# Scheduling and synchronisation of the mLSTM decay matrices across ScalarE, GpSimd and VectorE

A Trainium2 kernel in raw Bass, reviewed for correctness before it was run.

## The reference

~~~python
import math
import jax
import jax.numpy as jnp
from jax import lax
import numpy as np
D_MODEL = 1024
BATCH = 1
SEQ = 128
DEPTH = 2
DEC_BATCH = 1
DEC_SEQ = 512
PAST_LEN = 128
GRID_W = 64
NA_HEADS = 8
NA_HEAD_DIM = 64
NA_WIN_H = 8
NA_WIN_W = 16
ML_HEADS = 4
ML_HEAD_DIM = 128
ML_CHUNK = 128
CONV_WIDTH = 3
D_FF = 2816
N_MOD = 9
EPS = 1e-6
ATTN_QBLOCK = 128
N_AB = (DEPTH + 1) // 2
N_C = DEPTH // 2
NA_WIDTH = NA_HEADS * NA_HEAD_DIM
ML_WIDTH = ML_HEADS * ML_HEAD_DIM
AB_IN = 3 * NA_WIDTH + 4 * ML_WIDTH + 4 * ML_HEADS
AB_OUT = NA_WIDTH + ML_WIDTH
AB_SPLITS = (NA_WIDTH, 2 * NA_WIDTH, 3 * NA_WIDTH, 3 * NA_WIDTH + ML_WIDTH, 3 * NA_WIDTH + 2 * ML_WIDTH, 3 * NA_WIDTH + 3 * ML_WIDTH, 3 * NA_WIDTH + 4 * ML_WIDTH)
SC_WIDTH = D_MODEL
kernel_name = 'hybrid_dit_natten_mlstm_shortconv_step'
def rmsnorm(x, g):
    xf = x.astype(jnp.float32)
    y = xf * lax.rsqrt(jnp.mean(xf * xf, axis=-1, keepdims=True) + EPS)
    return (y * g.astype(jnp.float32)).astype(x.dtype)
def modulation(cond, w, b):
    m = jax.nn.silu(cond) @ w + b
    return m.reshape(cond.shape[0], 1, N_MOD, D_MODEL)
def modulate_in(x, g_pre, mod, j):
    return rmsnorm(x, g_pre) * (1.0 + mod[:, :, 3 * j + 1]) + mod[:, :, 3 * j]
def gated_residual(x, out, g_post, mod, j, weight):
    return x + weight * mod[:, :, 3 * j + 2] * rmsnorm(out, g_post)
def swiglu(h, w13, w2):
    a, g = jnp.split(h @ w13, 2, axis=-1)
    return (jax.nn.silu(g) * a) @ w2
def ffn_sublayer(x, mod, j, g_pre, g_post, w13, w2):
    h = modulate_in(x, g_pre, mod, j)
    return gated_residual(x, swiglu(h, w13, w2), g_post, mod, j, 0.5)
def split_heads(t, n_heads, head_dim):
    B, L, _ = t.shape
    return t.reshape(B, L, n_heads, head_dim).transpose(0, 2, 1, 3)
def merge_heads(t):
    B, H, L, dh = t.shape
    return t.transpose(0, 2, 1, 3).reshape(B, L, H * dh)
def dwconv_centred(u, w, b):
    L = u.shape[1]
    pad = CONV_WIDTH // 2
    up = jnp.pad(u, ((0, 0), (pad, pad), (0, 0)))
    y = b
    for i in range(CONV_WIDTH):
        y = y + up[:, i:i + L] * w[i]
    return y
def shortconv_mixer(h, w_in, conv_w, conv_b, w_out):
    gb, gc, xin = jnp.split(h @ w_in, 3, axis=-1)
    return (gb * dwconv_centred(gc * xin, conv_w, conv_b)) @ w_out
def context_attention(q, k, v):
    B, H, Lc, dh = q.shape
    nb = Lc // ATTN_QBLOCK
    scale = dh ** -0.5
    qb = jnp.moveaxis(q.reshape(B, H, nb, ATTN_QBLOCK, dh), 2, 0)
    def block(qblk):
        s = jnp.einsum('bhqd,bhkd->bhqk', qblk, k).astype(jnp.float32) * scale
        p = jax.nn.softmax(s, axis=-1).astype(v.dtype)
        return jnp.einsum('bhqk,bhkd->bhqd', p, v)
    o = lax.map(block, qb)
    return jnp.moveaxis(o, 0, 2).reshape(B, H, Lc, dh)
def na_latent(q, k, v, k_ctx, v_ctx, rpb):
    B, L, _ = q.shape
    R = L // GRID_W
    kh = min(NA_WIN_H, R)
    scale = NA_HEAD_DIM ** -0.5
    grid = lambda t: t.reshape(B, R, GRID_W, NA_HEADS, NA_HEAD_DIM).transpose(0, 3, 1, 2, 4)
    qg, kg, vg = grid(q), grid(k), grid(v)
    rows = jnp.arange(R)
    cols = jnp.arange(GRID_W)
    rs = jnp.clip(rows - kh // 2, 0, R - kh)
    cs = jnp.clip(cols - NA_WIN_W // 2, 0, GRID_W - NA_WIN_W)
    row_idx = rs[:, None] + jnp.arange(kh)[None, :]
    k_rows = kg[:, :, row_idx]
    v_rows = vg[:, :, row_idx]
    s_loc = jnp.einsum('bhrcd,bhrjwd->bhrcjw', qg, k_rows).astype(jnp.float32) * scale
    col_in = (cols[None, :] >= cs[:, None]) & (cols[None, :] < cs[:, None] + NA_WIN_W)
    dr = row_idx - rows[:, None] + (NA_WIN_H - 1)
    dc = jnp.clip(cols[None, :] - cols[:, None], -(NA_WIN_W - 1), NA_WIN_W - 1) + (NA_WIN_W - 1)
    bias = rpb[:, dr[:, None, :, None], dc[None, :, None, :]].astype(jnp.float32)
    s_loc = jnp.where(col_in[None, None, None, :, None, :], s_loc + bias[None], -jnp.inf)
    s_ctx = jnp.einsum('bhrcd,bhsd->bhrcs', qg, k_ctx).astype(jnp.float32) * scale
    n_loc = kh * GRID_W
    s_all = jnp.concatenate([s_loc.reshape(B, NA_HEADS, R, GRID_W, n_loc), s_ctx], axis=-1)
    p = jax.nn.softmax(s_all, axis=-1).astype(v.dtype)
    p_loc = p[..., :n_loc].reshape(B, NA_HEADS, R, GRID_W, kh, GRID_W)
    p_ctx = p[..., n_loc:]
    out = jnp.einsum('bhrcjw,bhrjwd->bhrcd', p_loc, v_rows) + jnp.einsum('bhrcs,bhsd->bhrcd', p_ctx, v_ctx)
    return out.transpose(0, 2, 3, 1, 4).reshape(B, L, NA_WIDTH)
def mlstm_scan(q, k, v, log_i, log_f, C0, n0, m0):
    B, H, L, dh = q.shape
    nc = L // ML_CHUNK
    chunks = lambda t: jnp.moveaxis(t.reshape((B, H, nc, ML_CHUNK) + t.shape[3:]), 2, 0)
    tril = jnp.tril(jnp.ones((ML_CHUNK, ML_CHUNK), dtype=bool))
    def step(carry, inp):
        C, n, m = carry
        qb, kb, vb, ib, fb = inp
        bcum = jnp.cumsum(fb, axis=-1)
        a = bcum + m[..., None]
        Dm = jnp.where(tril, bcum[..., :, None] - bcum[..., None, :] + ib[..., None, :], -jnp.inf)
        m_t = jnp.maximum(a, jnp.max(Dm, axis=-1))
        w_inter = jnp.exp(a - m_t)
        Wd = jnp.exp(Dm - m_t[..., None])
        s = jnp.einsum('bhtd,bhsd->bhts', qb, kb) * Wd
        num = w_inter[..., None] * jnp.einsum('bhtd,bhde->bhte', qb, C) + jnp.einsum('bhts,bhse->bhte', s, vb)
        den = w_inter * jnp.einsum('bhtd,bhd->bht', qb, n) + jnp.sum(s, axis=-1)
        h = num / jnp.maximum(jnp.abs(den), jnp.exp(-m_t))[..., None]
        w_last = Wd[..., -1, :]
        wi_last = w_inter[..., -1]
        C_new = wi_last[..., None, None] * C + jnp.einsum('bhs,bhsd,bhse->bhde', w_last, kb, vb)
        n_new = wi_last[..., None] * n + jnp.einsum('bhs,bhsd->bhd', w_last, kb)
        return (C_new, n_new, m_t[..., -1]), h
    (C, n, m), hs = lax.scan(step, (C0, n0, m0), (chunks(q), chunks(k), chunks(v), chunks(log_i), chunks(log_f)))
    h = jnp.moveaxis(hs, 0, 2).reshape(B, H, L, dh)
    return h, C, n, m
def mlstm_mixer(q, k, v, o, gates, gate_b, hnorm, C0, n0, m0):
    B, L, _ = q.shape
    dt = q.dtype
    f32 = jnp.float32
    qh = split_heads(q.astype(f32), ML_HEADS, ML_HEAD_DIM)
    kh = split_heads(k.astype(f32), ML_HEADS, ML_HEAD_DIM) * (ML_HEAD_DIM ** -0.5)
    vh = split_heads(v.astype(f32), ML_HEADS, ML_HEAD_DIM)
    g = (gates.astype(f32).reshape(B, L, 4, ML_HEADS) + gate_b.astype(f32)).transpose(2, 0, 3, 1)
    C0, n0, m0 = C0.astype(f32), n0.astype(f32), m0.astype(f32)
    h_f, Cf, nf, mf = mlstm_scan(qh, kh, vh, g[0], jax.nn.log_sigmoid(g[1]), C0[:, 0], n0[:, 0], m0[:, 0])
    flip = lambda t: jnp.flip(t, axis=2)
    h_b, Cb, nb, mb = mlstm_scan(flip(qh), flip(kh), flip(vh), flip(g[2]), flip(jax.nn.log_sigmoid(g[3])), C0[:, 1], n0[:, 1], m0[:, 1])
    h = (h_f + flip(h_b)).transpose(0, 2, 1, 3)
    h = rmsnorm(h, hnorm.reshape(ML_HEADS, ML_HEAD_DIM)).reshape(B, L, ML_WIDTH)
    out = (jax.nn.sigmoid(o.astype(f32)) * h).astype(dt)
    return out, jnp.stack([Cf, Cb], axis=1), jnp.stack([nf, nb], axis=1), jnp.stack([mf, mb], axis=1)
def ab_mixer_context(h, w_in, w_out, gate_b, hnorm):
    B = h.shape[0]
    qa, ka, va, qm, km, vm, om, gates = jnp.split(h @ w_in, AB_SPLITS, axis=-1)
    k_h = split_heads(ka, NA_HEADS, NA_HEAD_DIM)
    v_h = split_heads(va, NA_HEADS, NA_HEAD_DIM)
    a_out = merge_heads(context_attention(split_heads(qa, NA_HEADS, NA_HEAD_DIM), k_h, v_h))
    C0 = jnp.zeros((B, 2, ML_HEADS, ML_HEAD_DIM, ML_HEAD_DIM), jnp.float32)
    n0 = jnp.zeros((B, 2, ML_HEADS, ML_HEAD_DIM), jnp.float32)
    m0 = jnp.zeros((B, 2, ML_HEADS), jnp.float32)
    m_out, C, n, m = mlstm_mixer(qm, km, vm, om, gates, gate_b, hnorm, C0, n0, m0)
    out = jnp.concatenate([a_out, m_out], axis=-1) @ w_out
    return out, k_h, v_h, C, n, m
def ab_mixer_latent(h, k_ctx, v_ctx, C0, n0, m0, w_in, w_out, rpb, gate_b, hnorm):
    qa, ka, va, qm, km, vm, om, gates = jnp.split(h @ w_in, AB_SPLITS, axis=-1)
    a_out = na_latent(qa, ka, va, k_ctx, v_ctx, rpb)
    m_out, _, _, _ = mlstm_mixer(qm, km, vm, om, gates, gate_b, hnorm, C0, n0, m0)
    return jnp.concatenate([a_out, m_out], axis=-1) @ w_out
def setup_inputs(seed: int = 0) -> dict:
    key = jax.random.key(seed)
    ks = jax.random.split(key, 24)
    f32 = jnp.float32
    D = D_MODEL
    nrm = lambda k, shape, s: jax.random.normal(k, shape, f32) * s
    ig_b = nrm(ks[17], (N_AB, 2, 1, ML_HEADS), 0.1)
    fg_b = 3.0 + 3.0 * jax.random.uniform(ks[18], (N_AB, 2, 1, ML_HEADS), f32)
    return {
        'x_prompt': nrm(ks[0], (BATCH, SEQ, D), 1.0),
        'x_sample': nrm(ks[1], (DEC_BATCH, DEC_SEQ, D), 1.0),
        'cache_k': nrm(ks[2], (DEC_BATCH, N_AB, NA_HEADS, PAST_LEN, NA_HEAD_DIM), 1.0),
        'cache_v': nrm(ks[3], (DEC_BATCH, N_AB, NA_HEADS, PAST_LEN, NA_HEAD_DIM), 1.0),
        'state_C': nrm(ks[4], (DEC_BATCH, N_AB, 2, ML_HEADS, ML_HEAD_DIM, ML_HEAD_DIM), 0.3),
        'state_n': nrm(ks[5], (DEC_BATCH, N_AB, 2, ML_HEADS, ML_HEAD_DIM), 0.3),
        'state_m': nrm(ks[6], (DEC_BATCH, N_AB, 2, ML_HEADS), 1.0),
        'c': nrm(ks[7], (DEC_BATCH, D), 1.0),
        'c_ctx': nrm(ks[8], (D,), 1.0),
        'ada_w': nrm(ks[9], (DEPTH, D, N_MOD * D), 0.5 * D ** -0.5),
        'ada_b': nrm(ks[10], (DEPTH, N_MOD * D), 0.1),
        'norm_g': 1.0 + nrm(ks[11], (DEPTH, 3, 2, D), 0.05),
        'ffn_w13': nrm(ks[12], (DEPTH, 2, D, 2 * D_FF), D ** -0.5),
        'ffn_w2': nrm(ks[13], (DEPTH, 2, D_FF, D), D_FF ** -0.5),
        'ab_w_in': nrm(ks[14], (N_AB, D, AB_IN), D ** -0.5),
        'ab_w_out': nrm(ks[15], (N_AB, AB_OUT, D), AB_OUT ** -0.5),
        'na_rpb': nrm(ks[16], (N_AB, NA_HEADS, 2 * NA_WIN_H - 1, 2 * NA_WIN_W - 1), 0.1),
        'ml_gate_b': jnp.concatenate([ig_b, fg_b], axis=2).reshape(N_AB, 4, ML_HEADS),
        'ml_hnorm': 1.0 + nrm(ks[19], (N_AB, ML_WIDTH), 0.05),
        'sc_w_in': nrm(ks[20], (N_C, D, 3 * SC_WIDTH), D ** -0.5),
        'sc_conv_w': nrm(ks[21], (N_C, CONV_WIDTH, SC_WIDTH), CONV_WIDTH ** -0.5),
        'sc_conv_b': nrm(ks[22], (N_C, SC_WIDTH), 0.02),
        'sc_w_out': nrm(ks[23], (N_C, SC_WIDTH, D), SC_WIDTH ** -0.5),
    }
def reference(x_prompt, x_sample, cache_k, cache_v, state_C, state_n, state_m, c, c_ctx,
              ada_w, ada_b, norm_g, ffn_w13, ffn_w2, ab_w_in, ab_w_out, na_rpb, ml_gate_b, ml_hnorm,
              sc_w_in, sc_conv_w, sc_conv_b, sc_w_out):
    y_p, y_s = x_prompt, x_sample
    new_k, new_v, new_C, new_n, new_m = [], [], [], [], []
    for l in range(DEPTH):
        mod_p = modulation(c_ctx[None, :], ada_w[l], ada_b[l])
        mod_s = modulation(c, ada_w[l], ada_b[l])
        g = norm_g[l]
        y_p = ffn_sublayer(y_p, mod_p, 0, g[0, 0], g[0, 1], ffn_w13[l, 0], ffn_w2[l, 0])
        y_s = ffn_sublayer(y_s, mod_s, 0, g[0, 0], g[0, 1], ffn_w13[l, 0], ffn_w2[l, 0])
        h_p = modulate_in(y_p, g[1, 0], mod_p, 1)
        h_s = modulate_in(y_s, g[1, 0], mod_s, 1)
        j = l // 2
        if l % 2 == 0:
            out_p, k_c, v_c, C_c, n_c, m_c = ab_mixer_context(h_p, ab_w_in[j], ab_w_out[j], ml_gate_b[j], ml_hnorm[j])
            new_k.append(k_c)
            new_v.append(v_c)
            new_C.append(C_c)
            new_n.append(n_c)
            new_m.append(m_c)
            out_s = ab_mixer_latent(h_s, cache_k[:, j], cache_v[:, j], state_C[:, j], state_n[:, j], state_m[:, j],
                                    ab_w_in[j], ab_w_out[j], na_rpb[j], ml_gate_b[j], ml_hnorm[j])
        else:
            out_p = shortconv_mixer(h_p, sc_w_in[j], sc_conv_w[j], sc_conv_b[j], sc_w_out[j])
            out_s = shortconv_mixer(h_s, sc_w_in[j], sc_conv_w[j], sc_conv_b[j], sc_w_out[j])
        y_p = gated_residual(y_p, out_p, g[1, 1], mod_p, 1, 1.0)
        y_s = gated_residual(y_s, out_s, g[1, 1], mod_s, 1, 1.0)
        y_p = ffn_sublayer(y_p, mod_p, 2, g[2, 0], g[2, 1], ffn_w13[l, 1], ffn_w2[l, 1])
        y_s = ffn_sublayer(y_s, mod_s, 2, g[2, 0], g[2, 1], ffn_w13[l, 1], ffn_w2[l, 1])
    new_cache_k = jnp.stack(new_k, axis=1)
    new_cache_v = jnp.stack(new_v, axis=1)
    new_state_C = jnp.stack(new_C, axis=1)
    new_state_n = jnp.stack(new_n, axis=1)
    new_state_m = jnp.stack(new_m, axis=1)
    return (y_p, y_s, new_cache_k, new_cache_v, new_state_C, new_state_n, new_state_m)
_drawn_inputs = setup_inputs
def setup_inputs(seed=0):
    import zlib
    import numpy as np
    out = dict(_drawn_inputs(seed))
    spreads = {}
    factors = {'na_rpb': 37.588, 'ml_hnorm': 15.331, 'sc_conv_b': 8.0, 'cache_k': 6.852, 'cache_v': 5.73}
    for name, (base, spread) in spreads.items():
        noise = np.random.default_rng([zlib.crc32(name.encode()), seed]).standard_normal(out[name].shape)
        drawn = base * np.exp(spread * noise) if base else spread * noise
        out[name] = jnp.asarray(drawn.astype(out[name].dtype))
    for name, factor in factors.items():
        out[name] = (out[name] * factor).astype(out[name].dtype)
    return out
~~~

## The kernel before

This version failed with a data race:

~~~text
RaceCondition: Single-core race (core 0)
WRITE(decay0_152) without proper synchronization with prior op READ(decay0_152) which is Pool instruction #101, but this WRITE is only synchronized with Pool instructions through #99.
Prior Instruction I-12462 :  PL TensorTensor wait:S[tr_evac]>=8 out=[dt.float32@v_weighted_175_set:[[1032, 128], [1, 516]]] in=[dt.float32@vm_tok_137_set:[[2580, 128], [1, 516]], dt.float32@decay0_152_set+127:[[512, 128], [128, 4], [0, 129]]] op=AluOpType.mult  update:S[ml_vw]++1
Current Instruction I-12468 :  PL TensorTensor wait:S[ml_st]>=1 out=[dt.float32@decay0_152_set:[[512, 128], [1, 512]]] in=[dt.float32@M_spread4_164_set:[[512, 128], [1, 512]], dt.float32@mlmask_62_set:[[256, 128], [0, 4], [1, 128]]] op=AluOpType.add  update:S[ml_x]++1
~~~

Parts that the change does not touch are left out, as marked.

~~~python
from contextlib import ExitStack, contextmanager
import concourse.bass as bass
from concourse import mybir
F32 = mybir.dt.float32
F32R = mybir.dt.float32r
ALU = mybir.AluOpType
ACT = mybir.ActivationFunctionType
AX = mybir.AxisListType
P = 128
D = 1024
LAT, CTX = 512, 128
TOK = LAT + CTX
NT = TOK // P
CT = LAT // P
KD = D // P
HT = TOK // 2
FF = 2816
HF = FF // P // 2
NMOD = 9 * D
MODW = 512
PRO = 2 * D // MODW
JW = 256
SQ = 32
JB = JW // SQ
JOBS_MAX = 14
EPS = 1e-6
NAH, NAD = 8, 64
MLH, MLD = 4, 128
GRID_W, ROWS = 64, LAT // 64
WIN_H, WIN_W = 8, 16
DR, DC = 2 * WIN_H - 1, 2 * WIN_W - 1
PADW = 64
QW, KW = 16, 32
K0 = (0, 8, 24, 32)
KIND = (0, 1, 1, 2)
XS = (16, 8, 0)
XW = 48
NLOC = ROWS * KW
NS = NLOC + CTX
BIG = 1e30
AB_IN = 3 * NAH * NAD + 4 * MLH * MLD + 4 * MLH
NG = 4 * MLH
UNITS = ([("qa", j) for j in range(4)] + [("g", 0)] + [("ka", j) for j in range(4)] + [("va", j) for j in range(4)]
         + [(k, j) for j in range(4) for k in ("km", "qm")] + [(k, j) for j in range(4) for k in ("vm", "om")])
COL = {"qa": 0, "ka": 512, "va": 1024, "qm": 1536, "km": 2048, "vm": 2560, "om": 3072, "g": 3584}
SLOT = {"qa": 0, "ka": 4, "va": 16, "qm": 8, "km": 12, "vm": 16, "om": 16}
NU, NA0 = len(UNITS), 15
SLICES = ((0, 1), (2, 3), (4, 5), (6, 7))
LAG = 2
SUBS = ["ffn", "ab", "ffn", "ffn", "sc", "ffn"]
HELD = {HF: HF - 4, KD: KD - 4}
FFN_IN, FFN_OUT = 2 * HF, 2 * HF
AB_UNITS = (AB_IN - NG) // P
AB_OUT = 2 * KD
SC_IN, SC_OUT = 3 * KD, 2 * KD
COUNT = {"ffn": 2 * (FFN_IN + FFN_OUT) - HELD[HF], "ab": AB_UNITS + 1 + AB_OUT - HELD[KD], "sc": SC_IN + SC_OUT - HELD[KD]}
JOBS = {0: (0, 2 * D, (HF, HF), (3, 3)), 2: (1, 0, (HF, HF), (1, 1)), 3: (1, 6 * D, (HF, 0), (1, 0))}
for _s, _cols in ((0, NMOD - 2 * D), (2, 6 * D), (3, 3 * D)):
    assert (sum(JOBS[_s][2]) + sum(JOBS[_s][3])) * JW == _cols
LATE = (3, 0)
UB = [sum(COUNT[k] for k in SUBS[:s]) for s in range(len(SUBS) + 1)]
# ... lines 62 to 94 left out
def build(nc, x_prompt, x_sample, cache_k, cache_v, state_C, state_n, state_m, c, c_ctx, ada_w,
# ... lines 96 to 99 left out
    with ctx:
        sb = lambda name, shape, dt=F32: ctx.enter_context(nc.sbuf_tensor(name, shape, dt))
        sem = lambda name: ctx.enter_context(nc.semaphore(name))
# ... lines 103 to 117 left out
        X = take("x", [P, NT, D])
# ... lines 119 to 124 left out
        G = take("gate", [P, 2, D])
# ... lines 126 to 189 left out
        FT = at("featT", [P, 20, TOK], arena)
# ... lines 191 to 198 left out
        PT = at("probsT", [P, 2, NS], a3)
# ... lines 200 to 222 left out
        half = KD // 2 * TOK * 4
        Wx = [at(f"decay{q}", [P, MLH, P], z) for q, z in enumerate((a1 + 12288, a1 + 14336, hh + half, hh + half + 2048))]
        wi = at("w_inter", [P, 2, MLH, P], hh + half + 4096)
        htmp = at("h_tmp", [P, MLH, MLD], hh + half + 8192)
# ... lines 227 to 238 left out
        PS = ctx.enter_context(nc.psum_tensor("psum", [P, 8, 512], F32))
        pair = lambda b: PS[:, b:b + 2, :]
        IN = [pair(0), pair(2)]
        IN_V = [IN[p][:, :, 0:HT] for p in range(2)]
        flat = lambda ap: ap.rearrange("p a b -> p (a b)")
        turned = lambda b: flat(pair(b)).rearrange("p (k t) -> p k t", t=P)
        TR = lambda s, t: turned((6, 0, 6, 6, 4)[t] if s else (6, 4)[t % 2])
        MODSUM = 7
        OUT = [[4, 5, 6, 7, 0], [1, 2, 3, 4, 5]]
        halves = lambda ap: ap.rearrange("p (a b) -> p a b", a=2)
        modd = nc.dram_tensor("modulation", (2, 2, NMOD), F32, kind="Internal").ap()
        mrowd = nc.dram_tensor("M_rows_kept", (2, MLH, TOK), F32, kind="Internal").ap()
        biasd = nc.dram_tensor("bias_rep", (NAH * DR, QW, PADW), F32, kind="Internal").ap()
# ... lines 252 to 291 left out
        m_spread = [sem(f"m_spread{q}") for q in range(10)]
        ml_x, ml_w, ml_wi, ml_qk, ml_st, ml_qs, ml_vw, ml_num, ml_c, ml_h, ml_cs = (sem(n) for n in (
            "ml_x", "ml_w", "ml_wi", "ml_qk", "ml_st", "ml_qs", "ml_vw", "ml_num", "ml_c", "ml_h", "ml_cs"))
        ones_ok, st_out = sem("ones_ok"), sem("st_out")
        h_ssq_ok, h_r_ok, h_n_ok, hT2_done, hT2_evac = (sem(n) for n in (
# ... lines 297 to 300 left out
        for s, kind in enumerate(SUBS):
# ... lines 302 to 328 left out
            plan.append(ph)
        held_use = lambda s, i: sum(1 for q in range(s + 1) if plan[q][-1]["held"] > i)
        def inv(ph, n):
            first = ph["nin"] + ((n - ph["nin"]) % 2)
            return ph["iv"][n % 2] + (n - first) // 2 + 1
        def out_units(ph):
            K, H = ph["k"], ph["held"]
            return [(d, k) for d in range(2) for k in range(K) if not (d == 1 and k < H)]
        LOAD_HELD = {HF: (3, 6, 9, 9, 10, 10, 11), KD: (3, 4, 5, 6)}
        SPLIT_HELD = {HF: (5, 8, 11, 11, 12, 12, 13), KD: (6, 7, 8, 9)}
        AB_SPLIT = 6
        def held_at(ph, u):
            return [i for i in range(ph["held"]) if LOAD_HELD[ph["k"]][i] == u]
        HM = lambda s, t: (NT + 1) * (s - 1) + t + 1
        short = lambda s: plan[s][-1]["k"] == KD
        gated = lambda s, t: NT * sum(1 for q in range(s) if not short(q)) + t + 1
        early = lambda s: plan[s - 1][-1]["k"] == HF
        half_of = lambda u: slice(4 * (u // 2 % 2), 4 * (u // 2 % 2) + 4)
        OR = lambda ph, d, t: (ph["oe"] // NT + d) * (NT - 1) + t + 1
        OUT_LAST = lambda s: s + 1
        CB = 8
# ... lines 350 to 354 left out
        TURNED = {u: i + 1 for i, u in enumerate(turned_units)}
# ... lines 356 to 358 left out
        NI = NAH // 2 * NT
# ... lines 360 to 367 left out
        ML_STEPS = [(0, 0), (1, 3), (0, 1), (1, 2), (0, 2), (1, 1), (0, 3), (1, 0), (0, CT), (1, CT)]
# ... lines 369 to 375 left out
        def _(sp):
# ... lines 377 to 413 left out
            def load_bias(ph):
                J = ph["jobs"] + ph["late"]
# ... lines 416 to 418 left out
            def store_rows(ph):
                J = ph["jobs"] + ph["late"]
# ... lines 421 to 476 left out
            for s, kind in enumerate(SUBS):
                l, f = s // 3, s % 3 // 2
                for ph in plan[s]:
# ... lines 480 to 498 left out
                    else:
# ... lines 500 to 557 left out
                        for p in range(2):
                            sp.wait_ge(na_ok[p], NI)
                        for q, (dr, cc) in enumerate(ML_STEPS):
                            if q == 3:
                                sp.wait_ge(pe_unit, n)
# ... lines 563 to 569 left out
                        sp.wait_ge(st_out, 16 * 6)
                        sp.wait_ge(ml_h, len(ML_STEPS))
                        sp.wait_ge(mod_stored, 32)
                        load_gate(s)
# ... lines 574 to 581 left out
        def _(pe):
# ... lines 583 to 605 left out
            def sum_jobs(ph):
                J = ph["jobs"] + ph["late"]
# ... lines 608 to 682 left out
            def out_phase(s, ph, a_hi, a_lo, turns=None):
# ... lines 684 to 696 left out
                def bank_free(d, t):
                    if d == 0:
# ... lines 699 to 703 left out
                        if ph.get("ab"):
                            if t == NT - 1:
                                pe.wait_ge(ml_st, 8)
                            elif t < 2:
                                pe.wait_ge(ml_h, len(ML_STEPS))
                            else:
                                pe.wait_ge(ml_cs, len(NEEDS_STATE))
                    else:
                        if t == 0:
# ... lines 713 to 757 left out
            def mixing(ph):
# ... lines 759 to 877 left out
                def products(q):
                    dr, cc = ML_STEPS[q]
                    if q == 0:
                        pe.wait_ge(in_evac[0], ph["iv_end"][0])
# ... lines 882 to 889 left out
                def back(q):
                    dr, cc = ML_STEPS[q]
                    inter = cc < CT
                    pe.wait_ge(ml_st, q + 1)
# ... lines 894 to 907 left out
                    last.then_inc(ml_num, 1)
                    if q in NEEDS_STATE:
                        j = NEEDS_STATE.index(q)
                        pe.wait_ge(ml_vw, j + 1)
                        if j:
                            pe.wait_ge(ml_cs, j)
# ... lines 914 to 917 left out
                products(1)
                for q in range(len(ML_STEPS)):
                    if q + 2 in SCORE_STEPS:
                        products(q + 2)
                    back(q)
            def turn_heads(heads):
                if heads[0] == 0:
                    pe.wait_ge(h_n_ok, NT)
                    pe.wait_ge(ml_x, len(ML_STEPS))
                    pe.wait_ge(ml_wi, len(ML_STEPS))
                    pe.wait_ge(ml_st, len(ML_STEPS))
                    for h in range(MLH):
                        nc.tensor.transpose(PS[:, 3, h * P:(h + 1) * P], hsum[:, CT, h, :], ident[:])
# ... lines 931 to 936 left out
            ACT_HI, ACT_LO = lambda k: act_hi[:, k, :], lambda k: act_lo[:, k, :]
# ... lines 938 to 962 left out
        def _(act):
            A = nc.scalar.activation
# ... lines 965 to 1092 left out
                        if not (first(i) and r == 0):
                            split(nb + r + 1, i, 6, shape="out" if fin else None)
                        if r % 3 == 0:
                            act.wait_ge(pe_unit, nb + r + 1 + i * 6)
                            if r == 0:
                                act.wait_ge(act_ready, ph["ar"] + i * 2)
                            else:
                                act.wait_ge(act_ready, ph["ar"] + 1 + i * 2)
                            A(halves(sg[:]), IN_V[(nb + r) % 2], ACT.Copy).then_inc(in_evac[(nb + r) % 2], 1)
                body(0, False)
                with act.Fori(1, KD // 2 - 1) as i:
                    body(i, False)
                body(KD // 2 - 1, True)
            def mixing(ph):
                nb = ph["nin"]
                def evac_unit(u):
                    kind, j = UNITS[u]
                    n = nb + u
                    p = n % 2
                    act.wait_ge(pe_unit, n + 1)
                    if kind == "g":
                        A(halves(graw[:]), IN_V[p][0:NG], ACT.Copy).then_inc(in_evac[p], 1)
                        return
                    if kind == "qm":
                        act.wait_ge(col_done, 1)
                    if kind == "km":
                        act.wait_ge(r_mp, 1)
                        act.wait_ge(r_em, 1)
                        act.wait_ge(st_out, 32)
                    if kind == "vm":
                        act.wait_ge(v_done, 9)
                    if kind == "om":
                        act.wait_ge(tr_done, TURNED[u - 1])
                    scale = {"qa": NAD ** -0.5, "km": MLD ** -0.5}.get(kind)
                    kw = {} if scale is None else {"scale": scale}
                    o_ = FT[:, feat(u), :]
                    if kind in ("qa", "ka", "va"):
                        rows = lambda h, r0, r1: IN_V[p][:, h, (r0 - 5 * h) * GRID_W:(r1 - 5 * h) * GRID_W].rearrange("p (r b c) -> p r b c", r=r1 - r0, c=CB)
                        if kind == "qa":
                            A(by_query(o_)[:, 0:5], rows(0, 0, 5), ACT.Copy, **kw)
                            A(by_query(o_)[:, 5:8], rows(1, 5, 8), ACT.Copy, **kw)
                        else:
                            A(by_key(o_)[:, 0], rows(0, 0, 4), ACT.Copy, **kw)
                            A(by_key(o_)[:, 1, 0], rows(0, 4, 5)[:, 0], ACT.Copy, **kw)
                            A(by_key(o_)[:, 1, 1:4], rows(1, 5, 8), ACT.Copy, **kw)
                        A(o_[:, LAT:TOK], IN_V[p][:, 1, LAT - HT:HT], ACT.Copy, **kw).then_inc(in_evac[p], 1)
                        return
                    A(halves(o_), IN_V[p], ACT.Copy, **kw).then_inc(in_evac[p], 1)
                def probs(p, n):
                    act.wait_ge(na_nm[p], n + 1)
                    cols = slice(0 if head_tile(p, n)[1] < CT else NLOC, NS)
                    A(Sb[:, p, cols], Sb[:, p, cols], ACT.Exp, scale=-1.0, bias=small[:, p:p + 1],
                      accum_out=small[:, 8 + p:9 + p]).then_inc(na_p[p], 1)
                def keep_turned(p, n):
                    act.wait_ge(na_t[p], n + 1)
                    if n:
                        act.wait_ge(na_o[p], n)
                    cols = slice(0 if head_tile(p, n)[1] < CT else NLOC, NS)
                    A(PT[:, p, cols], PS[:, 6 + p, cols], ACT.Copy).then_inc(na_pt[p], 1)
                def attend(m, b):
                    if m is None:
                        return
                    if b == 0:
                        for p, n in streams(m - 1):
                            keep_turned(p, n)
                        for p, n in streams(m):
                            probs(p, n)
                    if head_pair(m, b) is not None:
                        attention_hi(head_pair(m, b))
                def values(i):
                    act.wait_ge(v_done, i + 1)
                    act.wait_ge(M_moved, 16)
                    act.wait_ge(col_done, 1)
                    A(va[:, i, :], PS[:, 4 + i % 4, :], ACT.Copy).then_inc(v_evac, 1)
                def attention_hi(k):
                    for p in range(2):
                        act.wait_ge(na_ok[p], NT * (k + 1))
                    src = flat(atok[:, k % 2])
                    o_ = mix[:, 0, 0, k, :]
                    A(o_[:, 0:LAT].rearrange("p (r b c) -> p b r c", r=ROWS, c=CB), src[:, 0:LAT].rearrange("p (b r c) -> p b r c", r=ROWS, c=CB), ACT.Copy)
                    A(o_[:, LAT:TOK], src[:, LAT:TOK], ACT.Copy).then_inc(aT_hi, 1)
                def log_forget():
                    act.wait_ge(g_rows, 1)
                    fg = grow[:, 1::2, :]
                    A(mrw[:], fg, ACT.Abs).then_inc(r_abs, 1)
                    act.wait_ge(r_abs, 1)
                    A(mrw[:], mrw[:], ACT.Exp, scale=-1.0).then_inc(r_exp, 1)
                    act.wait_ge(r_exp, 1)
                    A(mrw[:], mrw[:], ACT.Ln, bias=1.0).then_inc(r_ln, 1)
                def decay(q):
                    dr, cc = ML_STEPS[q]
                    act.wait_ge(ml_x, q + 1)
                    act.wait_ge(col_ok, 2)
                    for h in range(MLH):
                        last = A(Wx[q % 4][:, h, :], Wx[q % 4][:, h, :], ACT.Exp, scale=-1.0, bias=ecol[:, 0, dr, cc, h:h + 1])
                    last.then_inc(ml_w, 1)
                for u in range(NU):
                    if u and u != 7:
                        split(nb + u + 1, shape="gates" if u + 1 < NU and UNITS[u + 1][0] == "g" else "out" if u + 1 == NU else None)
                    if u in (13, 14):
                        values(4 * (u - 13) + 1)
                        values(4 * (u - 13) + 3)
                    for z in range(len(SLICES) - 1):
                        attend(*slot(u, z))
                    if u == NU - 1:
                        decay(0)
                        decay(1)
                    evac_unit(u)
                    attend(*slot(u, len(SLICES) - 1))
                    if u == 6:
                        split(nb + u + 2)
                        log_forget()
                    if u == 9:
                        act.wait_ge(r_m, 1)
                        A(emrow[:], mrw[:], ACT.Exp, scale=-1.0).then_inc(r_em, 1)
                    if u == 10:
                        act.wait_ge(kc_done, 1)
                        A(kcT[:].rearrange("p a b -> p (a b)"), PS[:, 6, :], ACT.Copy).then_inc(kc_evac, 1)
                whole = [z[1] for q, z in enumerate(ML_STEPS) if z[1] in [y[1] for y in ML_STEPS[:q]]]
                whole_at = [q for q, z in enumerate(ML_STEPS) if z[1] in [y[1] for y in ML_STEPS[:q]]]
                def head_squares(n):
                    act.wait_ge(ml_h, whole_at[n] + 1)
                    if n:
                        act.wait_ge(h_ssq_ok, n)
                    c4 = whole[n] * MLH
                    for h in range(MLH):
                        last = A(htmp[:, h, :], hsum[:, whole[n], h, :], ACT.Square, accum_out=hssq[:, c4 + h:c4 + h + 1])
                    last.then_inc(h_ssq_ok, 1)
                for q, (dr, cc) in enumerate(ML_STEPS):
                    if q >= 2:
                        decay(q)
                    if q >= 2:
                        act.wait_ge(ml_qs, min(q - 1, 8))
                        act.wait_ge(ml_cs, sum(1 for z in NEEDS_STATE if z < q - 1))
                    for h in range(MLH):
                        last = A(wi[:, q % 2, h, :], Mb[q][:, h, :], ACT.Exp, scale=-1.0, bias=mpb[:, h, dr, cc:cc + 1])
                    last.then_inc(ml_wi, 1)
                    if q - 2 in whole_at:
                        head_squares(whole_at.index(q - 2))
                    if q in (1, 3, 5):
                        split(ph["nout"] + (q + 1) // 2, shape="out", u=(q + 1) // 2)
                head_squares(NT - 1)
                act.wait_ge(in_evac[0], ph["iv_end"][0])
                act.wait_ge(in_evac[1], ph["iv_end"][1])
                A(FT[:, 16:20, :], FT[:, 16:20, :], ACT.Sigmoid).then_inc(om_ok, 1)
                for u in range(4, AB_SPLIT):
                    split(ph["nout"] + u, shape="out", u=u)
            for s, kind in enumerate(SUBS):
                boundary(s) if s else opening()
                for ph in plan[s]:
                    if kind == "ffn":
                        ffn_in(ph)
                    elif kind == "sc":
                        sc_in(ph)
                    else:
                        mixing(ph)
                    out_splits(s, ph, ph is plan[s][-1])
            closing()
        @block.gpsimd
        def _(pool):
            own = Steps(pool, s_pool)
            pool.memset(halfneg[:], -0.5).then_inc(neg_ok, 1)
            pool.wait_ge(neg_ok, 1)
            pool.wait_ge(s_ident, 16)
            def rsqrt(dst, tmp, src, width, scale):
                own.link(pool.tensor_scalar(tmp, src, scale, EPS, ALU.mult, ALU.add))
                return pool.tensor_tensor(dst, tmp, halfneg[:, 0:width], ALU.pow)
            def gate_first_half(s, t):
                pool.wait_ge(ssq_half, NT * s + t + 1)
                if t == 0 and not short(s):
                    pool.wait_ge(gate_ready, s + 1)
                if s:
                    pool.wait_ge(r_post, NT * s)
                eps = pool.tensor_scalar(msq[:, 0, t:t + 1], ssq[:, 0, t:t + 1], EPS, None, ALU.add)
                if short(s):
                    eps.then_inc(gated_half, 1)
                    return
                pool.tensor_tensor(part[:, t, 0:512], part[:, t, 0:512], G[:, cond(t), 0:512], ALU.mult).then_inc(gated_half, 1)
            def post_r(s, t):
                pool.wait_ge(ssq_post, NT * s + t + 1)
                pool.wait_ge(gated_half, NT * (s + 1))
                own.link(pool.tensor_tensor(msq[:, 1, t:t + 1], ssq[:, 1, t:t + 1], msq[:, 0, t:t + 1], ALU.add))
                pool.tensor_tensor(rms[:, 1, t:t + 1], msq[:, 1, t:t + 1], halfneg[:, 0:1], ALU.pow).then_inc(r_post, 1)
            def pre_r(s, t):
                pool.wait_ge(ssq_pre, NT * s + t + 1)
                rsqrt(rms[:, 0, t:t + 1], msq[:, 2, t:t + 1], ssq[:, 2, t:t + 1], 1, 1.0).then_inc(r_pre, 1)
            for s, kind in enumerate(SUBS):
                for q in range(NT):
                    if s:
                        post_r(s - 1, q)
                    pre_r(s, q)
                if kind == "sc":
                    pool.wait_ge(hT_ready, HM(s, NT))
                    pool.memset(upad[:], 0.0).then_inc(conv_zero, 1)
                if kind == "ab":
                    pool.wait_ge(hT_ready, HM(s, NT))
                    pool.memset(padsb[:], 0.0).then_inc(pad_zero, 1)
                    pool.memset(vmt[:, :, :, MLD:MLD + 1], 1.0).then_inc(ones_ok, 1)
                    pool.memset(T2[:, :, :, NLOC:NS], 0.0).then_inc(ones_ok, 1)
                    pool.wait_ge(ones_ok, 2)
                    pool.wait_ge(s_const, 144)
                    for h in range(NAH):
                        pool.wait_ge(bias_loaded, 32 * ROWS * (h + 1))
                        if h >= 2:
                            pool.wait_ge(na_nm[h % 2], NT * (h // 2) - 1)
                        blocks = lambda ap: ap.rearrange("p r (b c) -> p b r c", c=CB)
                        for kind in range(3):
                            mask = namask[:, kind, None, :].to_broadcast([P, ROWS // 2, KW])
                            for a in range(2):
                                last = pool.tensor_tensor(T2[:, h % 2, kind, a * P:(a + 1) * P].rearrange("p (b r c) -> p b r c", r=ROWS // 2, c=CB),
                                                          blocks(rawb[:, 4 * a:4 * a + 4, XS[kind]:XS[kind] + KW]), blocks(mask), ALU.add)
                        last.then_inc(bias_ok, 1)
                    nv = 0
                    whole_at = [q for q, z in enumerate(ML_STEPS) if z[1] in [y[1] for y in ML_STEPS[:q]]]
                    whole = [z[1] for q, z in enumerate(ML_STEPS) if z[1] in [y[1] for y in ML_STEPS[:q]]]
                    def head_r(n):
                        pool.wait_ge(h_ssq_ok, n + 1)
                        c4 = slice(whole[n] * MLH, (whole[n] + 1) * MLH)
                        rsqrt(hr[:, c4], hms[:, c4], hssq[:, c4], MLH, 1.0 / MLD).then_inc(h_r_ok, 1)
                    def masked(q):
                        pool.wait_ge(m_spread[q], 16)
                        if q == 2:
                            pool.wait_ge(pe_unit, plan[s][0]["nout"])
                        if q >= 4:
                            pool.wait_ge(ml_st, q - 3)
                        mask = mlmask[:, ML_STEPS[q][0], None, :].to_broadcast([P, MLH, P])
                        pool.tensor_tensor(Wx[q % 4][:], Mb[q][:], mask, ALU.add).then_inc(ml_x, 1)
                    masked(0)
                    masked(1)
                    for q, (dr, cc) in enumerate(ML_STEPS):
                        edge = P - 1 if dr == 0 else 0
                        if cc < CT:
                            pool.wait_ge(ml_wi, q + 1)
                            if q >= 2:
                                pool.wait_ge(ml_num, q - 1)
                            pool.tensor_tensor(qs[:, q % 2], FT[:, 8:12, cc * P:(cc + 1) * P], wi[:, q % 2], ALU.mult).then_inc(ml_qs, 1)
                        if q in NEEDS_STATE:
                            pool.wait_ge(ml_w, q + 1)
                            if q == 0:
                                pool.wait_ge(tr_evac, len(TURNED))
                            if nv >= 2:
                                pool.wait_ge(ml_c, nv - 1)
                            wl = Wx[q % 4][:, :, edge:edge + 1].to_broadcast([P, MLH, MLD + 1])
                            pool.tensor_tensor(vw[:, nv % 2], vmt[:, cc], wl, ALU.mult).then_inc(ml_vw, 1)
                            nv += 1
                        if q < 2:
                            masked(q + 2)
                        if q + 4 < len(ML_STEPS):
                            masked(q + 4)
                        if q - 2 in whole_at:
                            head_r(whole_at.index(q - 2))
                    head_r(NT - 1)
                for t in range(NT):
                    gate_first_half(s, t)
            for t in range(NT):
                post_r(len(SUBS) - 1, t)
        @block.vector
        def _(dve):
            own = Steps(dve, s_dve)
            V = nc.vector
            def job_half(ph, q, h, i=0, turn=True):
                j = ph["jb"] + q
                dve.wait_ge(ada_loaded[h], (i + (j + 1)) * 16)
                if h == 1:
                    own.wait_back(0)
                for k in range(KD // 2):
                    for cd in range(2):
                        if k:
                            own.wait_back(1)
                        col = csil[:, cd, h * (KD // 2) + k:h * (KD // 2) + k + 1]
                        w = ada[:, h, k, :]
                        if h == 0 and k == 0:
                            ins = V.tensor_scalar(acc[:, cd, :], w, col, None, ALU.mult)
                        else:
                            ins = V.scalar_tensor_tensor(acc[:, cd, :], w, col, acc[:, cd, :], ALU.mult, ALU.add)
                        own.mark(ins)
                own.wait_back(0)
                dve.sem_inc(ada_used[h], 1)
                if h == 1 and turn:
                    job_turn(ph, q, i)
            def job_turn(ph, q, i=0):
                j = ph["jb"] + q
                need(dve, red_ok, i + j)
                own.link(V.transpose(accT[:].rearrange("p a b -> p (a b)"), acc[:].rearrange("p a b -> p (a b)")))
                V.tensor_reduce(red[:, :, bass.ds((i + q) * JB, JB)], accT[:].rearrange("p a (b c) -> p a b c", c=SQ),
                                    AX.X, ALU.add).then_inc(red_ok, 1)
            def job_rows(ph):
                n = (ph["jobs"] + ph["late"]) * JB
                dve.wait_ge(mod_sum, ph["bt"] + 1)
                dve.wait_ge(bias_in, (ph["bt"] + 1) * 16)
                need(dve, mod_stored, ph["bt"] * 16)
                V.tensor_tensor(mrow[0:n], PS[0:n, MODSUM, 0:2 * SQ].rearrange("p (a b) -> p a b", a=2),
                                adab[0:n, None, :].to_broadcast([n, 2, SQ]), ALU.add).then_inc(mrow_ok, 1)
            def split(n, i=0, per=0, shape=None, u=0):
                dve.wait_ge(w_hi_ok, n + 1 + i * per)
                a, b, d_ = raw[:, n % 2], w_hi[:, n % 2], w_lo[:, n % 2]
                if shape == "out":
                    a, b, d_ = a[:, 0:4, :], b[:, half_of(u), :], d_[:, half_of(u), :]
                elif shape == "gates":
                    a, b, d_ = (z[:, :, 0:NG] for z in (a, b, d_))
                V.tensor_tensor(d_, a, b.bitcast(F32), ALU.subtract).then_inc(w_lo_ok, 1)
            def split_held(s, ph, i):
                dve.wait_ge(held_hi_ok, plan[s][-1]["hb"] + i + 1)
                hi, lo, src = held_of(ph, i)
                V.tensor_tensor(lo, src, hi.bitcast(F32), ALU.subtract).then_inc(held_lo_ok, 1)
            def scale_cols(s):
                dve.wait_ge(cols_loaded, 16 + 48 * s)
                m = mcol[:, s % 2, 1]
                g = gpre[:, s % 2, None, :].to_broadcast([P, 2, KD])
                V.scalar_tensor_tensor(m, m, 1.0, g, ALU.add, ALU.mult).then_inc(cols_ready, 1)
            def gate_tile(s):
                dve.wait_ge(gate_loaded, 32 * (s + 1))
                w = 1.0 if s % 3 == 1 else 0.5
                V.scalar_tensor_tensor(G[:], G[:], w, gpost[:, None, :].to_broadcast([P, 2, D]), ALU.mult, ALU.mult).then_inc(gate_ready, 1)
            def gate_second_half(s, t):
                if short(s):
                    return
                dve.wait_ge(out_evac, plan[s][-1]["oe"] + NT + t + 1)
                V.tensor_tensor(part[:, t, 512:D], ub[:], G[:, cond(t), 512:D], ALU.mult).then_inc(gated_rest, 1)
            def add_out(s, t):
                dve.wait_ge(r_post, NT * s + t + 1)
                if short(s):
                    dve.wait_ge(out_evac, plan[s][-1]["oe"] + NT + t + 1)
                else:
                    dve.wait_ge(gated_rest, gated(s, t))
                V.scalar_tensor_tensor(X[:, t, :], part[:, t, :], rms[:, 1, t:t + 1], X[:, t, :], ALU.mult, ALU.add).then_inc(x_new, 1)
            def norm_x(s, t):
                dve.wait_ge(r_pre, NT * s + t + 1)
                if s == 0 and t == 0:
                    dve.wait_ge(s_x, 32)
                V.tensor_scalar(part[:, t, :], X[:, t, :], rms[:, 0, t:t + 1], None, ALU.mult).then_inc(xn_ok, 1)
            def split_h(s, t):
                tok = slice(t * P, (t + 1) * P)
                parts = (slice(0, KD // 2), slice(KD // 2, KD)) if t == NT - 1 else (slice(0, KD),)
                for z, ks in enumerate(parts):
                    dve.wait_ge(hmod_ok, HM(s, t) + z)
                    own.link(V.tensor_copy(hT_hi[:, ks, tok], h_mod[:, ks, tok]))
                    V.tensor_tensor(hT_lo[:, ks, tok], h_mod[:, ks, tok], hT_hi[:, ks, tok].bitcast(F32), ALU.subtract).then_inc(hT_ready, 1)
            def evac(ph, d, t):
                if ph["k"] == KD:
                    s = [q[-1]["oe"] for q in plan].index(ph["oe"])
                    cols = slice(d * 512, (d + 1) * 512)
                    if d == 0 and t == 0:
                        dve.wait_ge(gate_ready, s + 1)
                    dve.wait_ge((ssq_half, ssq_post)[d], NT * s + t + 1)
                    V.tensor_tensor(part[:, t, cols], PS[:, OUT[d][t], :], G[:, cond(t), cols], ALU.mult).then_inc(out_evac, 1)
                    return
                if t < NT - 1:
                    dve.wait_ge(out_ready, OR(ph, d, t))
                elif d and ph["held"]:
                    dve.wait_ge(out_last, sum(1 for q in plan if q[-1]["oe"] <= ph["oe"]))
                else:
                    dve.wait_ge(pe_unit, ph["nout"] + (len(out_units(ph)) if d else ph["k"]))
                old = part[:, t, d * 512:(d + 1) * 512]
                dst = ub[:] if ph["held"] and d else old
                src = PS[:, OUT[d][t], :]
# ... lines 1449 to 1612 left out
            def mixing(ph):
# ... lines 1614 to 1732 left out
                def score(q):
                    dve.wait_ge(ml_w, q + 1)
                    dve.wait_ge(ml_qk, sum(1 for z in SCORE_STEPS if z <= q))
                    if q >= 2:
                        dve.wait_ge(ml_num, q - 1)
                    V.tensor_tensor(STs[:, q % 2], PS[:, SCORE_BANK[q], :].rearrange("p (h t) -> p h t", h=MLH), Wx[q % 4][:], ALU.mult).then_inc(ml_st, 1)
                def finish(q):
                    dr, cc = ML_STEPS[q]
                    edge = P - 1 if dr == 0 else 0
                    dve.wait_ge(ml_num, q + 1)
# ... lines 1743 to 1751 left out
                    else:
                        seen.add(cc)
                        r_ = den[:, q % 2, :, None].to_broadcast([P, MLH, MLD])
                        V.tensor_tensor(hsum[:, cc], num[:, :, 0:MLD], r_, ALU.mult).then_inc(ml_h, 1)
                    if q in NEEDS_STATE:
                        j = NEEDS_STATE.index(q)
                        dve.wait_ge(ml_c, j + 1)
                        dve.wait_ge(ml_wi, q + 1)
# ... lines 1760 to 1765 left out
                        last.then_inc(ml_cs, 1)
                whole = [cc for q, (dr, cc) in enumerate(ML_STEPS) if cc in [z[1] for z in ML_STEPS[:q]]]
                def head_scale(n):
                    cc = whole[n]
                    dve.wait_ge(h_r_ok, n + 1)
                    r_ = hr[:, cc * MLH:(cc + 1) * MLH, None].to_broadcast([P, MLH, MLD])
                    V.tensor_tensor(hsum[:, cc], hsum[:, cc], r_, ALU.mult).then_inc(h_n_ok, 1)
                whole_at = [q for q, z in enumerate(ML_STEPS) if z[1] in [y[1] for y in ML_STEPS[:q]]]
                score(0)
                dve.wait_ge(aT_evac, 4)
                dve.sem_inc(act_ready, KD // 2)
                for q in range(len(ML_STEPS)):
                    if q + 1 < len(ML_STEPS):
                        score(q + 1)
                    finish(q)
# ... lines 1781 to 1810 left out
SCORE_STEPS = [0, 1, 2, 3, 8]
SCORE_BANK = [0, 1, 2, 3, 3, 2, 1, 0, 3, 3]
NEEDS_STATE = [0, 1, 2, 3, 4, 5, 8, 9]
_INS = ['x_prompt', 'x_sample', 'cache_k', 'cache_v', 'state_C', 'state_n', 'state_m', 'c', 'c_ctx', 'ada_w',
        'ada_b', 'norm_g', 'ffn_w13', 'ffn_w2', 'ab_w_in', 'ab_w_out', 'na_rpb', 'ml_gate_b', 'ml_hnorm',
        'sc_w_in', 'sc_conv_w', 'sc_conv_b', 'sc_w_out']
_OUTS = [(1, 128, 1024), (1, 512, 1024), (1, 1, 8, 128, 64), (1, 1, 8, 128, 64), (1, 1, 2, 4, 128, 128),
# ... lines 1818 to 1830 left out
def kernel(**inputs):
# ... lines 1832 to 1839 left out
    for name, a in data.items():
        arrays[f"in_{name}_dram"] = a
        args.append(nc.dram_tensor(f"in_{name}_dram", a.shape, _mybir.dt.from_np(a.dtype), kind="ExternalInput").ap())
    for i, shape in enumerate(_OUTS):
        args.append(nc.dram_tensor(f"out_{i}_dram", shape, _mybir.dt.float32, kind="ExternalOutput").ap())
# ... lines 1845 to 1848 left out
~~~

## The change

The four rotating `Wx` buffers hold the masked decay matrices. The change removes a hazard on their reuse: `masked(q)` now also waits on `ml_vw`, so a buffer is overwritten only once the `vw` product that reads it has finished. On ScalarE, `decay` moves two steps ahead, to just after the `wi` exponentials of step `q`. VectorE and GpSimd should then find their decay weights ready earlier.

~~~diff
--- before.py
+++ after.py
@@ -1219,15 +1219,15 @@
                         last = A(htmp[:, h, :], hsum[:, whole[n], h, :], ACT.Square, accum_out=hssq[:, c4 + h:c4 + h + 1])
                     last.then_inc(h_ssq_ok, 1)
                 for q, (dr, cc) in enumerate(ML_STEPS):
                     if q >= 2:
-                        decay(q)
-                    if q >= 2:
                         act.wait_ge(ml_qs, min(q - 1, 8))
                         act.wait_ge(ml_cs, sum(1 for z in NEEDS_STATE if z < q - 1))
                     for h in range(MLH):
                         last = A(wi[:, q % 2, h, :], Mb[q][:, h, :], ACT.Exp, scale=-1.0, bias=mpb[:, h, dr, cc:cc + 1])
                     last.then_inc(ml_wi, 1)
+                    if q + 2 < len(ML_STEPS):
+                        decay(q + 2)
                     if q - 2 in whole_at:
                         head_squares(whole_at.index(q - 2))
                     if q in (1, 3, 5):
                         split(ph["nout"] + (q + 1) // 2, shape="out", u=(q + 1) // 2)
@@ -1314,8 +1314,9 @@
                         if q == 2:
                             pool.wait_ge(pe_unit, plan[s][0]["nout"])
                         if q >= 4:
                             pool.wait_ge(ml_st, q - 3)
+                            pool.wait_ge(ml_vw, sum(1 for z in NEEDS_STATE if z <= q - 4))
                         mask = mlmask[:, ML_STEPS[q][0], None, :].to_broadcast([P, MLH, P])
                         pool.tensor_tensor(Wx[q % 4][:], Mb[q][:], mask, ALU.add).then_inc(ml_x, 1)
                     masked(0)
                     masked(1)
~~~

## The check

The check is the build for the chip, then a run in the instruction-level simulator with its race detector on. The run must end, and the outputs must be finite and agree with the reference within bounds. The ways it can end:

A. it passes
B. a data race: two accesses to the same memory (SBUF, PSUM or DRAM) that nothing orders, a PSUM bank conflict among them
C. a semaphore race: a wait that different increments can meet, or an increment or clear that is not ordered with a wait and can change what the wait sees
D. deadlock or hang: instructions wait on each other for ever, whether the build finds the cycle, the simulator stops, or the run times out
E. NaN or inf turns up in an output or on the way
F. wrong values: finite, but they differ from the reference by more than the check allows
G. a read of memory that was never written or still holds another tile's data, or an access out of bounds
H. the build refuses the kernel: no space, an operand or instruction that the hardware rules do not allow, or a check of the builder such as low-precision accumulation
I. the chip stops the program with an error

## The review, before the run

**Reported race, GpSimd `vw` against `masked`.** The new line is `pool.wait_ge(ml_vw, sum(1 for z in NEEDS_STATE if z <= q - 4))`.
- It asks for 1, 2, 3, 4, 5, 6 at q = 4..9.
- `vw(q-4)` is issued in loop trip q-4, before `masked(q)` in the same trip, so Pool cannot block on itself.
- The other users of `Wx[q % 4]` are covered by `ml_st >= q-3`. `score(q-4)` has then read the buffer, and it waited on `ml_w`, so `decay(q-4)` is finished too. This reuse is closed.

**`ml_x`, GpSimd to ScalarE.** `decay(q)` waits `act.wait_ge(ml_x, q + 1)`, which is right only if Pool issues `masked` in index order. It does not.
- Before the loop Pool issues `masked(0)` and `masked(1)`.
- Trip 0 runs `if q < 2: masked(q + 2)` and then `masked(q + 4)`, so 2 and then 4. Trip 1 issues 3 and 5. Later trips issue 6, 7, 8, 9.
- The order is 0, 1, 2, **4, 3**, 5, 6, 7, 8, 9. The fourth increment belongs to `masked(4)`; `masked(3)` is the fifth.
- `decay(3)` waits for 4 and is released by `masked(4)`.

Nothing else orders `decay(3)` after `masked(3)`.
- On ScalarE the sequence is `wi(0)`, `decay(2)` (`ml_x >= 3`), `wi(1)` (no waits, since q < 2), `decay(3)` (`ml_x >= 4`, `col_ok`).
- On Pool, `masked(3)` follows `masked(4)`, then `qs(1)`, which waits `ml_wi >= 2`, then `vw(1)`.
- So `decay(3)` is free once `wi(1)` and `masked(4)` are done, while Pool still has `qs(1)` and `vw(1)` ahead of `masked(3)`.
- `decay(3)` therefore reads and rewrites `Wx[3]` first, on old bytes. `masked(3)` then writes the same bytes, waiting only on `m_spread[3]`: both of its extra guards need q == 2 or q >= 4.
- Pool's knowledge of ScalarE stops at `ml_wi >= 2` and `ml_w >= 2`; `decay(3)` is after both. Whichever side ran first, the pair would be unordered.

The old text had the same count mismatch. Its run stopped at `masked(4)`, which Pool issues before `masked(3)`. Moving `decay(3)` directly behind `wi(1)` makes the overlap almost certain.

**Other `ml_x` waits.** `decay(2)` needs 3, met by `masked(2)`. `decay(4)` needs 5, by which time 4 and 3 are both done. From 5 on, count and index agree. Only step 3 is wrong.

**Deadlock.**
- `decay(2)` needs `masked(2)`, which needs `qs(0)`, `vw(0)`, the spread DMA and the input units. None of these needs `wi(1)`.
- `masked(4)` needs `score(0)`, which needs `decay(0)`, already issued in the unit loop.
- `decay(8)` needs `ml_st >= 5` and `decay(9)` needs `ml_st >= 6`. Those scores use decays issued at least two trips earlier.
- The out `split` at q = 1 now comes after `decay(3)`. The matching VectorE split is not shown, which leaves a small doubt.

**Other buffers.**
- `wi[:, q % 2]` is guarded by `ml_qs` for Pool and `ml_cs` for VectorE; both lines stay ahead of the write.
- The `Mb[q]` read in `wi(q)` relies on ScalarE having observed `ml_x` for step q. `decay(q)` still precedes `wi(q)`, so this holds; for step 3 it is `decay(4)`, also ahead of `wi(3)`, whose wait for 5 covers `masked(3)`.
- `qs` waits on `ml_num`, and `vw` on `ml_c`; both are unchanged.
- PSUM banks are untouched.

**Numerics and stale bytes.** `Wx[3]` sits at `hh + half + 2048`, in space that apparently held earlier activations. The premature exponential would act on unrelated numbers. Wrong values would follow if the run were allowed to continue, but the race check should stop it when `masked(3)` writes. A stale-read complaint at `decay(3)` is the main alternative.

Least trusted place: `act.wait_ge(ml_x, q + 1)` at q = 3 against Pool's issue order 2, 4, 3, 5.

Chances: A 3%, B 86%, C 2%, D 3%, E 1%, F 2%, G 2%, H 0.5%, I 0.5%.

Forecast: B

## The result

The version read memory that it had not written, or went out of bounds.

~~~text
RuntimeError: Attempt to read data for sbuf tensor decay3_155 (id: 112) accessed memory that's potentially conflicting with
  - hT_hi_50 (line 103, 
~~~

## The repair

A later version passed the same check. Against the failing version:

~~~diff
--- before.py
+++ after.py
@@ -1330,22 +1330,22 @@
                         if q in NEEDS_STATE:
                             pool.wait_ge(ml_w, q + 1)
                             if q == 0:
                                 pool.wait_ge(tr_evac, len(TURNED))
                             if nv >= 2:
                                 pool.wait_ge(ml_c, nv - 1)
                             wl = Wx[q % 4][:, :, edge:edge + 1].to_broadcast([P, MLH, MLD + 1])
                             pool.tensor_tensor(vw[:, nv % 2], vmt[:, cc], wl, ALU.mult).then_inc(ml_vw, 1)
                             nv += 1
-                        if q < 2:
-                            masked(q + 2)
-                        if q + 4 < len(ML_STEPS):
-                            masked(q + 4)
+                        if q == 0:
+                            masked(2)
+                        if q + 3 < len(ML_STEPS):
+                            masked(q + 3)
                         if q - 2 in whole_at:
                             head_r(whole_at.index(q - 2))
                     head_r(NT - 1)
                 for t in range(NT):
                     gate_first_half(s, t)
             for t in range(NT):
                 post_r(len(SUBS) - 1, t)
         @block.vector
         def _(dve):
~~~

## Why

**The fault.** `decay(q)` on ScalarE waits with `act.wait_ge(ml_x, q + 1)`. That count names step q only if GpSimd issues `masked` in index order, and these unchanged lines do not:

- `if q < 2:` / `masked(q + 2)`
- `if q + 4 < len(ML_STEPS):` / `masked(q + 4)`

Steps 0 and 1 are issued before the loop. Trip 0 issues 2 and then 4. Trip 1 issues 3 and then 5. The increments of `ml_x` therefore come from steps 0, 1, 2, 4, 3, 5, 6, 7, 8, 9. The fourth one belongs to `masked(4)`, yet `decay(3)` takes it for its own.

**The order of events.** After the change ScalarE runs `wi(0)`, `decay(2)`, `wi(1)`, `decay(3)`. GpSimd in trip 0 runs `qs(0)`, `vw(0)`, `masked(2)`, `masked(4)`. In trip 1 it runs `qs(1)`, `vw(1)` and only then `masked(3)`.

`masked(4)` brings `ml_x` to 4 and releases `decay(3)` while `masked(3)` is still ahead in GpSimd's stream. Its activation reads `Wx[3]`, the buffer `decay3`. This is the first use of that buffer, so nothing has been written to it under that name. `Wx[3]` lies at `hh + half + 2048`, and the message says these bytes may conflict with `hT_hi_50`. The simulator refuses the read.

No other printed reader of `Wx[3]` can come earlier. `score(3)` and `vw(3)` both wait for `ml_w` to reach 4, and the fourth increment of `ml_w` is `decay(3)` itself.

**What the change did.** The wrong issue order was already there. The earlier run stopped at `masked(4)`, which comes before `masked(3)` in GpSimd's stream. The new `ml_vw` wait closes that first race. For `decay(3)` to pass its wait, `masked(4)` must have completed, so the run got past the old failure. Moving `decay(3)` from after `wi(2)` to directly after `wi(1)` let it run earlier. It added no ordering with `masked(3)`, and there was none before.

**The repair.** `if q == 0:` / `masked(2)` followed by `masked(q + 3)` gives 2 and 3 in trip 0, 4 in trip 1, 5 in trip 2, and so on to 9 in trip 6. The increments now follow the index: `ml_x >= q + 1` means that `masked(q)` is done. This cures the fault, because the read really does follow the write.

The order also keeps the guards in `masked` sound:

- For q of 4 and above, `masked(q)` now sits in trip q-3. `vw(q-4)` is in an earlier trip, so GpSimd cannot block on its own `ml_vw` wait.
- `masked(3)` still follows `masked(2)`, whose `pe_unit` wait covers the reuse of the `hT_hi` space.

The price is that steps 4 to 9 are issued one trip later. Both of the repair's conditions belong to the reordering, and none of its lines is unrelated. Swapping only 3 and 4, with `masked(2)`, `masked(3)`, `masked(4)` in trip 0 and `masked(5)` in trip 1, would also restore the order (not run).

**Not settled.** The message is cut off after `hT_hi_50`, so it does not print the reading instruction or any further tensors. That the reader is `decay(3)` follows from the code as printed.

## On a chip

The fault is real on a chip: "Trainium Architecture — The Big Picture" in the Trainium skill says the engines run in parallel and synchronise only through semaphores, and no semaphore orders `decay(3)` after `masked(3)`. ScalarE could exponentiate leftover bytes, and `masked(3)` could later overwrite the result with unexponentiated sums, so step 3 could give wrong numbers without an error. The second half rests on the code; no chip run is shown.

## The review in hindsight

The review named the right cause: the issue order 0, 1, 2, 4, 3 against `act.wait_ge(ml_x, q + 1)`, with `decay(3)` released by `masked(4)`. It chose B, and the result was G.

The step that went wrong is "the race check should stop it when `masked(3)` writes." It assumed that the first complaint would come at the later write. The review had already written "`decay(3)` therefore reads and rewrites `Wx[3]` first, on old bytes". In that order the read is the earlier event.

Two facts in the printed code pointed to G. Step 3 is the first use of `Wx[3]`, since `q % 4` is 3 for no smaller q, so `masked(3)` was meant to be the first instruction to write it. And `Wx[3]` is placed by `hh + half + 2048`, apparently over other storage, as the review noted. A read there meets bytes that belong to an earlier tensor, which the simulator refuses at once. The review did name "A stale-read complaint at `decay(3)`" as the main alternative, but gave it 2%.

## What to carry to other kernels

When several instructions increment one semaphore and the waiter uses a step index as the count, write out the producer's real issue order over the first trips, and compare it with the index. Loops that issue ahead by two different distances, such as `q + 2` and `q + 4`, are one place where the two can part. When a consumer can outrun its producer, ask whether the buffer was ever written before: a first use over reused storage can stop as a refused read before any later write is reported as a race.
